# A change to a kernel

A Trainium2 kernel in Tile for eight cores. Each change is traced through the code before it is run; then its result is given, and at the end why.

## The inputs

From the reference program:

~~~python
D_MODEL = 1024
BATCH = 1
SEQ = 2048
DEPTH = 1
DEC_BATCH = 1
DEC_SEQ = 256
PAST_LEN = 128
MIX_WIDTH = D_MODEL
FNET_WIDTH = D_MODEL // 2
FNET_GROUPS = 4
FNET_GROUP_DIM = FNET_WIDTH // FNET_GROUPS
RET_WIDTH = MIX_WIDTH - FNET_WIDTH
RET_HEADS = 4
RET_HEAD_DIM = RET_WIDTH // RET_HEADS
D_FF = 4 * D_MODEL
CHUNK = 128
ROPE_BASE = 10000.0
EPS = 1e-6
N_MOD = 6
IN_WIDTH = FNET_WIDTH + 4 * RET_WIDTH
SPLITS = (FNET_WIDTH, FNET_WIDTH + RET_WIDTH, FNET_WIDTH + 2 * RET_WIDTH, FNET_WIDTH + 3 * RET_WIDTH)
DECAY_OFFSET_FWD = 0.0
DECAY_OFFSET_BWD = 0.5
kernel_name = "hymba_fnet_retnet_adaln_encoder"
_drawn_inputs = setup_float32
def setup_float32(seed: int = 0) -> dict:
    key = jax.random.key(0)
    ks = jax.random.split(key, 16)
    f32 = jnp.float32
    nrm = lambda k, shape, s: jax.random.normal(k, shape, f32) * s
    return {
        "x_prompt": nrm(ks[0], (BATCH, SEQ, D_MODEL), 1.0),
        "x_sample": nrm(ks[1], (DEC_BATCH, DEC_SEQ, D_MODEL), 1.0),
        "c_prompt": nrm(ks[2], (BATCH, D_MODEL), 1.0),
        "c_sample": nrm(ks[3], (DEC_BATCH, D_MODEL), 1.0),
        "ada_w": nrm(ks[4], (DEPTH, D_MODEL, N_MOD * D_MODEL), 0.5 * D_MODEL ** -0.5),
        "ada_b": nrm(ks[5], (DEPTH, N_MOD * D_MODEL), 0.02),
        "norm_mix": 1.0 + nrm(ks[6], (DEPTH, D_MODEL), 0.02),
        "w_in": nrm(ks[7], (DEPTH, D_MODEL, IN_WIDTH), D_MODEL ** -0.5),
        "w_fnet": nrm(ks[8], (DEPTH, FNET_GROUPS, FNET_GROUP_DIM, FNET_GROUP_DIM), FNET_GROUP_DIM ** -0.5),
        "w_out": nrm(ks[9], (DEPTH, MIX_WIDTH, D_MODEL), MIX_WIDTH ** -0.5),
        "norm_mlp": 1.0 + nrm(ks[10], (DEPTH, D_MODEL), 0.02),
        "w_mlp_in": nrm(ks[11], (DEPTH, D_MODEL, D_FF), D_MODEL ** -0.5),
        "w_mlp_out": nrm(ks[12], (DEPTH, D_FF, D_MODEL), D_FF ** -0.5),
        "norm_final": 1.0 + nrm(ks[13], (D_MODEL,), 0.02),
    }
def setup_float32(seed=0):
    import zlib
    import numpy as np
    out = dict(_drawn_inputs(seed))
    spreads = {}
    factors = {'norm_mix': 8.0, 'norm_mlp': 6.355, 'norm_final': 2.75}
    for name, (base, spread) in spreads.items():
        noise = np.random.default_rng([zlib.crc32(name.encode()), seed]).standard_normal(out[name].shape)
        drawn = base * np.exp(spread * noise) if base else spread * noise
        out[name] = __import__('jax').numpy.asarray(drawn.astype(out[name].dtype))
    for name, factor in factors.items():
        out[name] = (out[name] * factor).astype(out[name].dtype)
    return out
def setup_inputs():
    return {k: jnp.asarray(v).astype(jnp.bfloat16) for k, v in setup_float32(0).items()}
~~~

## The kernel

This version passes the check below. Parts that the changes do not touch are left out, as marked.

~~~python
import math
import numpy as np
import ml_dtypes
import concourse.bass as bass
import concourse.tile as tile
from concourse import mybir
from concourse.libnrt import PhysicalAddress, get_dma_mask_from_physical, logical_to_physical_core_id
BF = mybir.dt.bfloat16
F32 = mybir.dt.float32
ACT = mybir.ActivationFunctionType
ALU = mybir.AluOpType
AX = mybir.AxisListType
SP_, SS_ = 2048, 256
D = 1024
EPS = 1e-6
GROUPS = [list(range(8))]
_AX8 = ("core_a", "core_b", "hbm")
def input_shard_spec():
    return {
        "x_sample": (None, _AX8, None),
    }
def _bf(a):
    return np.ascontiguousarray(np.asarray(a, np.float32)).astype(ml_dtypes.bfloat16)
def _tables():
    T = {}
# ... lines 26 to 47 left out
    def rot(pos):
        ang = pos[..., None] * inv
        c, s = np.cos(ang), np.sin(ang)
        return np.stack([np.concatenate([c, c], -1), np.concatenate([-s, s], -1)], -2)
# ... lines 52 to 81 left out
def kernel(tc, ins, outs):
    nc = tc.nc
    T = {k: nc.inline_tensor(v, name="tab_" + k) for k, v in _tables().items()}
    V, S, G, PE = nc.vector, nc.scalar, nc.gpsimd, nc.tensor
    MULT, ADD, SUB = ALU.mult, ALU.add, ALU.subtract
    DEP = mybir.DependencyInfo(mybir.DependencyClass.Sync, mybir.DependencyReason.DATA)
    SCHED = mybir.DependencyInfo(mybir.DependencyClass.NoSync, mybir.DependencyReason.SCHED_ONLY)
    triggers = []
    def exchange(pairs, stream, after=None, **pat):
        outs_ = [o for o, _ in pairs]
        with tc.collective(replica_groups=GROUPS, shared_outs=outs_, sems=1, stream=stream) as cc:
            (recv,) = cc.sems
            inc = 0
            for o, i in pairs:
                inc += cc.remote_dma_broadcast_einops(o, i, remote_sem=recv, **pat)
                if after is not None:
                    tc.add_manual_dep(cc.last_trigger.ins, after.ins.name, DEP)
                if triggers:
                    tc.add_manual_dep(cc.last_trigger.ins, triggers[-1].ins.name, SCHED)
                triggers.append(cc.last_trigger)
            cc.wait_inc(recv, inc, acquire=outs_)
    def route(arm, rank):
        mine = arm.logical % 8
        node = arm.node_id_4
        me = logical_to_physical_core_id(arm.logical, node)
        peer = logical_to_physical_core_id(arm.logical - mine + rank, node)
        pa = PhysicalAddress.from_phys(peer, node_id=node)
        return pa.pnc, pa.rid, get_dma_mask_from_physical(me, peer)
    def to_rank0(pairs, bufs):
        count = len(pairs(1))
        with tc.collective(replica_groups=GROUPS, shared_outs=bufs, sems=count, stream="out") as cc:
            for arm in tc.SwitchCoreId([mybir.EngineType.Pool], n=128):
                mine = arm.logical % 8
                if mine == 0:
                    cc.wait_entry_barrier(synchronizes=bufs)
                    inc = 0
                    for r in range(1, 8):
                        me = logical_to_physical_core_id(arm.logical, arm.node_id_4)
                        peer = logical_to_physical_core_id(arm.logical + r, arm.node_id_4)
                        inc += get_dma_mask_from_physical(peer, me).bit_count()
                    for recv, (o, _, whole) in zip(cc.sems, pairs(1)):
                        cc.wait_inc(recv, inc, acquire=[whole])
                else:
                    pnc, rid, mask = route(arm, 0)
                    for recv, (o, i, _) in zip(cc.sems, pairs(mine)):
                        cc.remote_dma(o, i, remote_sem=recv, pid=pnc, routing_id=rid, dma_engine_mask=mask)
    bulk = []
    def load(out, in_, after=None, lag=2):
        d = nc.sync.dma_start(out=out, in_=in_)
        if after is not None:
            tc.add_manual_dep(d.ins, after.ins.name, DEP)
        if len(bulk) >= lag:
            tc.add_manual_dep(d.ins, bulk[-lag].ins.name, DEP)
        bulk.append(d)
        return d
    ORD = {mybir.EngineType.PE, mybir.EngineType.DVE, mybir.EngineType.Activation, mybir.EngineType.SP}
    with (tc.sbuf_pool(name="A", bufs=1) as A, tc.psum_pool(name="ps", bufs=1) as PSP,
          tc.manual_schedule(engines=ORD)):
        def mm(shape=(128, 512), dt=F32):
            return PSP.tile(list(shape), dt, name="mm", tag="mm", bufs=5)
        def trp(shape):
            return PSP.tile(list(shape), BF, name="tr", tag="tr", bufs=2)
        def small(shape):
            return PSP.tile(list(shape), F32, name="sm", tag="sm", bufs=1)
        def sb(name, shape, dt=BF, tag=None, bufs=1):
            return A.tile(list(shape), dt, name=name, tag=tag or name, bufs=bufs)
        def ring(name, shape=(128, 8, 512)):
            return A.tile(list(shape), BF, name=name, tag="w", bufs=11)
        def sl(name):
            return T[name][bass.ds(pid, 1)].squeeze(0)
        adaw = ins["ada_w"][0].rearrange("(k p) n -> p k n", p=128)
        winv = ins["w_in"][0].rearrange("(k p) n -> p k n", p=128)
# ... lines 154 to 158 left out
        S.preload_act_table_set("silu_and_others")
        win = [None] * 5
        win[0] = ring("win0")
        S.dma_start(out=win[0][:, 0:8:4, :], in_=winv[:, 0:8:4, 0:512])
        S.dma_start(out=craw[0:8, :], in_=ins["c_prompt"][0].rearrange("(k p) -> k p", p=128))
        S.dma_start(out=craw[8:16, :], in_=ins["c_sample"][0].rearrange("(k p) -> k p", p=128))
        graw = sb("graw", (56, 128))
        graw2 = sb("graw2", (16, 128))
        pid = nc.sync.partition_id()
        G.memset(identb[:], 0.0)
        G.affine_select(out=identb[:], in_=identb[:], compare_op=ALU.not_equal, fill=1.0, base=0,
                        pattern=[[-1, 128]], channel_multiplier=1)
        nc.sync.dma_start(out=adaA[:], in_=adaw[:, :, bass.ds(pid * 256, 256)])
        nc.sync.dma_start(out=xp[:, 0, :], in_=ins["x_prompt"][0][bass.ds(pid * 128, 128), :])
        nc.sync.dma_start(out=xp[:, 1, :], in_=ins["x_prompt"][0][bass.ds(pid * -128 + 1920, 128), :])
        nc.sync.dma_start(out=graw[8:56, :], in_=ins["ada_b"][0].rearrange("(k p) -> k p", p=128))
        nc.sync.dma_start(out=graw[0:8, :], in_=ins["norm_mix"][0].rearrange("(k p) -> k p", p=128))
        nc.sync.dma_start(out=xsm[:], in_=ins["x_sample"][0])
        load(win[0][:, 1:8:4, :], winv[:, 1:8:4, 0:512])
        eps = sb("eps", (128, 1), F32)
        V.memset(eps[:], EPS)
        onesb = sb("onesb", (128, 512))
        V.memset(onesb[:], 1.0)
        cT = sb("cT", (128, 8, 2, 32))
        V.memset(cT[:], 0.0)
        ssq = sb("ssq", (128, 5), F32)
        V.memset(ssq[:], 1.0)
        def warm(n, tag="mm", bufs=5):
            pw = PSP.tile([128, 512], F32, name="pw", tag=tag, bufs=bufs)
            for _ in range(n):
                PE.matmul(pw[:], lhsT=onesb[:, 0:128], rhs=onesb[:], start=True, stop=True)
        warm(8)
        csil = sb("csil", (16, 128))
        junk = sb("junk", (128, 1024), tag="rsq", bufs=2)
# ... lines 193 to 196 left out
        V.tensor_copy(cT[:, :, :, 0], pc[:].rearrange("p (c k) -> p k c", c=2))
        def mods_mm(wt, n, nm):
            pm = small([128, n])
            for k in range(8):
                for q in range(4):
                    PE.matmul(pm[q * 32:(q + 1) * 32, :], lhsT=cT[:, k, q // 2, :],
                              rhs=wt[:, k, (q % 2) * n:(q % 2 + 1) * n],
                              start=(k == 0), stop=(k == 7), skip_group_check=True)
            mo = sb("mo" + nm, (128, n))
            last = (S.copy if nm == "B" else V.tensor_copy)(mo[:], pm[:])
            mg = sb("mg" + nm, (4, 8, n), tag="st" if nm == "A" else "adaA")
            exchange([(mg[:], mo[0:128:32, :])], "m" + nm, repeat="R q f -> S q R f")
            return mg, last
        def mods_t(mg, n, bT, nm, pool=None):
            z = n // 128
            pt = pool((128, 8, z, 4), BF) if pool else trp([128, 8, z, 4])
            for r in range(8):
                for i in range(z):
                    PE.transpose(pt[:, r, i, :], mg[:, r, i * 128:(i + 1) * 128], identb[0:4, 0:4])
            mt = sb("mt" + nm, (128, 16 * z, 2), F32)
            for c in range(2):
                V.tensor_tensor(mt[:, :, c].rearrange("p (r h i) -> p r h i", r=8, h=2),
                                pt[:, :, :, 2 * c:2 * c + 2].rearrange("p r i h -> p r h i"),
                                bT.rearrange("p (r h i) -> p r h i", r=8, h=2), ADD)
            return mt
        xT = sb("xT", (128, 8, 288))
        hT = sb("hT", (128, 8, 288))
        dg = sb("dg", (128, 2, 128), tag="rt1", bufs=2)
        xns = sb("xns", (32, 1024), tag="xns")
        rawT = []
        def raw_t(t):
            pt = mm((128, 8, 128), BF)
            for k in range(8):
                PE.transpose(pt[:, k, :], xp[:, t, k * 128:(k + 1) * 128], identb[:])
            rawT.append(pt)
        junk2 = sb("junk2", (128, 1024), tag="rsq", bufs=2)
        lnv = sb("lnv", (128, 3), F32)
        rstd = sb("rstd", (128, 3), F32)
        def rst(t, P=128):
            S.activation(lnv[0:P, t:t + 1], ssq[0:P, t:t + 1], ACT.Ln, bias=eps[0:P, :], scale=1.0 / D)
            S.activation(rstd[0:P, t:t + 1], lnv[0:P, t:t + 1], ACT.Exp, scale=-0.5)
        mgA, moA = mods_mm(adaA, 128, "A")
        gT = sb("gT", (128, 72), F32)
        for a in (2, 3):
            load(win[0][:, a:8:4, :], winv[:, a:8:4, 0:512], after=moA, lag=9)
        raw_t(0)
        xt_ = [mm((128, 2, 2, 128)) for _ in range(4)]
        warm(2, "tr", 2)
        pg = trp((128, 56))
        PE.transpose(pg[:], graw[:], identb[0:56, 0:56])
        for t in range(2):
            V.scalar_tensor_tensor(junk2[:, 0:512], xp[:, t, 0:512], 1.0, xp[:, t, 0:512], MULT, MULT,
                                   accum_out=ssq[:, t:t + 1])
            S.activation(junk[:, 512:1024], xp[:, t, 512:1024], ACT.Square, accum_out=ssq[:, 3 + t:4 + t])
        V.tensor_tensor(ssq[:, 0:2], ssq[:, 0:2], ssq[:, 3:5], ADD)
        S.activation(lnv[:, 0:2], ssq[:, 0:2], ACT.Ln, bias=eps[:], scale=1.0 / D)
        S.activation(rstd[:, 0:2], lnv[:, 0:2], ACT.Exp, scale=-0.5)
        V.tensor_copy(gT[:, 0:56], pg[:])
        S.copy(xT[:, :, 0:128], rawT[0][:])
        warm(2, "tr", 2)
        mtA = mods_t(mgA, 128, gT[:, 8:24], "A")
        for t in range(2):
            V.tensor_scalar(dg[:, t, :], identb[:], rstd[:, t:t + 1], None, MULT)
        warm(1, "tr", 2)
        G1 = sb("G1", (128, 8, 2), F32)
        V.scalar_tensor_tensor(G1[:], mtA[:, 8:16, :], 1.0, gT[:, 0:8].unsqueeze(2).to_broadcast([128, 8, 2]), ADD, MULT)
        for b in (0, 2, 1, 3):
            for t in range(2):
                for k in range(2):
                    f0 = (2 * b + k) * 128
                    PE.matmul(xt_[b][:, k, t, :], lhsT=xp[:, t, f0:f0 + 128], rhs=dg[:, t, :], start=True, stop=True)
        def mod1(eng, dst, src, k, c):
            if eng is S:
                S.activation(dst, src, ACT.Identity, bias=mtA[:, k, c:c + 1], scale=G1[:, k, c:c + 1])
            else:
                V.tensor_scalar(dst, src, G1[:, k, c:c + 1], mtA[:, k, c:c + 1], MULT, ADD)
        for k in (0, 4, 1, 5, 2, 6, 3, 7):
            mod1(S if k >= 4 else V, hT[:, k, 0:256], xt_[k // 2][:, k % 2].rearrange("p t i -> p (t i)"), k, 0)
        S.activation(junk[0:32, :], xsm[:], ACT.Square, accum_out=ssq[0:32, 2:3])
        rst(2, 32)
        V.tensor_scalar(xns[:], xsm[:], rstd[0:32, 2:3], None, MULT)
        win1a = []
        def loadw(i, lag=2):
            win[i] = ring(f"win{i}")
            for a in range(2):
                d = load(win[i][:, a * 4:a * 4 + 4, :], winv[:, a * 4:a * 4 + 4, i * 512:(i + 1) * 512],
                         lag=lag if a == 0 else 2)
                if i == 1:
                    win1a.append(d)
        def cst(name, shape, dt=BF, src=None):
            t = sb("c_" + name, shape, dt)
            nc.sync.dma_start(out=t[:], in_=src if src is not None else T[name][:])
            return t
        loadw(2, 4)
        rot = cst("rot", (128, 2, 2, 128), src=sl("rot"))
        rots = cst("rots", (32, 2, 128), src=sl("rots"))
        zeta = cst("zeta", (128, 2, 2, 4), src=sl("zeta"))
        nc.sync.dma_start(out=graw2[0:8, :], in_=ins["norm_mlp"][0].rearrange("(k p) -> k p", p=128))
        nc.sync.dma_start(out=graw2[8:16, :], in_=ins["norm_final"][:].rearrange("(k p) -> k p", p=128))
        zetaf = sb("zetaf", (128, 8), F32)
        V.tensor_copy(zetaf[:].rearrange("p (t h) -> p t h", t=2), zeta[:, :, 1, :])
        loadw(3)
        gam = cst("gam", (128, 1), F32, src=sl("gam"))
        cs = cst("cs", (128, 2, 128))
        wf = cst("wf", (128, 4, 128), src=ins["w_fnet"][0].rearrange("g c d -> c g d"))
        loadw(1)
        loadw(4)
        dft_ = ring("dft", (128, 4096))
        load(dft_[:, 0:2080], sl("dft"))
        dft = dft_[:, 0:2080].rearrange("p (c f) -> p c f", c=8)
        mxt = ring("mxt", (128, 4096))
        load(mxt[:, 0:512], T["mask"][:].rearrange("p h i -> p (h i)"))
        load(mxt[:, 512:2560], sl("xi"), lag=3)
        mask = mxt[:, 0:512].rearrange("p (h i) -> p h i", h=4)
        xi = mxt[:, 512:2560].rearrange("p (a h i) -> p a h i", a=2, h=4)
        dfts = cst("dfts", (128, 2, 64), src=sl("dfts"))
        masks = cst("masks", (128, 256), src=sl("masks"))
        adaB = ring("adaB", (128, 8, 512))
        for a in range(2):
            load(adaB[:, a * 4:a * 4 + 4, :], adaw[:, a * 4:a * 4 + 4, bass.ds(pid * 512 + 2048, 512)])
        woutv = ins["w_out"][0].rearrange("(k p) n -> p k n", p=128)
        wout, wout_loads = [], []
        for i in range(2):
            wout.append(ring(f"wout{i}"))
            for a in range(2):
                wout_loads.append((wout[i][:, a * 4:a * 4 + 4, :], woutv[:, a * 4:a * 4 + 4, i * 512:(i + 1) * 512]))
# ... lines 323 to 327 left out
        def proj(i, t):
            ps = mm()
            for j, k in enumerate((0, 4, 1, 5, 2, 6, 3, 7)):
                PE.matmul(ps[:], lhsT=hT[:, k, t * 128:(t + 1) * 128], rhs=win[i][:, k, :],
                          start=(j == 0), stop=(j == 7))
            return ps
        def rotary(dst, src, cosb, sina, sinb, P, nm, E=V, ops=None):
            t1 = sb("rt1" + nm, (P, 4, 128), tag="rt1", bufs=2)
            t2 = sb("rt2" + nm, (P, 4, 2, 64), tag="rt2", bufs=2)
            s4 = src.rearrange("p (h z d) -> p h z d", h=4, z=2)
            todo = [
                (t1[:], src.rearrange("p (h d) -> p h d", h=4), cosb.unsqueeze(1).to_broadcast([P, 4, 128]), MULT),
                (t2[:, :, 0, :], s4[:, :, 1, :], sina.unsqueeze(1).to_broadcast([P, 4, 64]), MULT),
                (t2[:, :, 1, :], s4[:, :, 0, :], sinb.unsqueeze(1).to_broadcast([P, 4, 64]), MULT),
                (dst, t1[:].rearrange("p h d -> p (h d)"), t2[:].rearrange("p h z d -> p (h z d)"), ADD)]
            for args in todo:
                if ops is None:
                    E.tensor_tensor(*args)
                else:
                    ops.append(lambda args=args: E.tensor_tensor(*args))
        ug = sb("ug", (128, 8, 2, 512), tag="big")
        S.copy(u[:, 0, :], proj(0, 0)[:])
        raw_t(1)
        S.copy(u[:, 1, :], proj(0, 1)[:])
        pt2 = trp([128, 8, 32])
        for k in range(8):
            PE.transpose(pt2[:, k, :], xns[:, k * 128:(k + 1) * 128], identb[0:32, 0:32])
        exchange([(ug[:], u[:])], "u", after=win1a[0], repeat="R p t f -> S p R t f")
        for k in range(8):
            mod1(V, hT[:, k, 256:288], pt2[:, k, :], k, 1)
        for t in range(2):
            raw = sb(f"rawk{t}", (128, 512), tag="raw", bufs=2)
            S.copy(raw[:], proj(2, t)[:])
            rotary(kr[:, t, :], raw[:], rot[:, t, 0, :], rot[:, t, 1, 0:64], rot[:, t, 1, 64:128], 128, f"k{t}")
            if t == 1:
                S.copy(xT[:, :, 128:256], rawT[1][:])
        pt = trp([128, 8, 32])
        for k in range(8):
            PE.transpose(pt[:, k, :], xsm[:, k * 128:(k + 1) * 128], identb[0:32, 0:32])
        S.copy(xT[:, :, 256:288], pt[:])
        pg = trp([128, 16])
        PE.transpose(pg[:], graw2[:], identb[0:16, 0:16])
        V.tensor_copy(gT[:, 56:72], pg[:])
        vz = sb("vz", (128, 2, 2, 512), tag="xp")
        for t in range(2):
            S.copy(v[:, t, :], proj(3, t)[:])
            V.tensor_tensor(vz[:, t, 0, :].rearrange("p (h e) -> p h e", h=4),
                            v[:, t, :].rearrange("p (h e) -> p h e", h=4),
                            zeta[:, t, 0, :].unsqueeze(2).to_broadcast([128, 4, 128]), MULT)
            for h in range(4):
                S.activation(vz[:, t, 1, h * 128:(h + 1) * 128], v[:, t, h * 128:(h + 1) * 128], ACT.Copy,
                             scale=zetaf[:, t * 4 + h:t * 4 + h + 1])
        rawq = [sb(f"rawq{t}", (128, 512), tag="raw", bufs=2) for t in range(2)]
        def rotary_ops(t):
            ops = []
            rotary(qr[:, t, :], rawq[t][:], rot[:, t, 0, :], rot[:, t, 1, 0:64], rot[:, t, 1, 64:128], 128, f"q{t}",
                   ops=ops)
            return ops
        def rotary_q(t):
            for op in rotary_ops(t):
                op()
# ... lines 389 to 393 left out
        def uo_op(c):
            V.tensor_tensor(ulo[:, c], ulo[:, c], uhi[:, c], SUB)
# ... lines 396 to 435 left out
        rotary(sp[:, 3, :], raws[:, 1, :], rots[:, 0, :], rots[:, 1, 0:64], rots[:, 1, 64:128], 32, "qs", G)
        def qk_t(src):
            pt = trp([128, 4, 2, 128])
            for t in range(2):
                for h in range(4):
                    PE.transpose(pt[:, h, t, :], src[:, t, h * 128:(h + 1) * 128], identb[:])
            return pt
        kTs = sb("kTs", (128, 4, 2, 128), tag="raws")
        qTs = sb("qTs", (128, 4, 32))
        def sample_t():
            pt = trp([128, 4, 2, 128])
            for jc in range(2):
                for h in range(4):
                    PE.transpose(pt[:, h, jc, :], sgv[:, jc, 1, h * 128:(h + 1) * 128], identb[:])
            S.copy(kTs[:], pt[:])
            pt = trp([128, 4, 32])
            for h in range(4):
                PE.transpose(pt[:, h, :], sp[:, 3, h * 128:(h + 1) * 128], identb[0:32, 0:32])
            S.copy(qTs[:], pt[:])
        kT = sb("kT", (128, 4, 2, 128), tag="rsq", bufs=2)
        qT = sb("qT", (128, 4, 256))
        cdw = sb("cdw", (128, 3, 4, 128))
        pkt = qk_t(kr)
        pcd = []
        for i in range(2):
            pcd.append(mm())
            PE.matmul(pcd[i][:], lhsT=cs[:, i, :], rhs=wf[:].rearrange("c g d -> c (g d)"), start=True, stop=True)
        S.preload_act_table_set("silu_and_others")
        S.copy(kT[:], pkt[:])
        pid_a = nc.partition_id(engines=[mybir.EngineType.SP, mybir.EngineType.Activation])
        sgl = sb("sgl", (128, 4, 288))
        for m in range(4):
            ps = mm()
            for k in range(8):
                PE.matmul(ps[:, 0:288], lhsT=win[4][:, k, m * 128:(m + 1) * 128], rhs=hT[:, k, :],
                          start=(k == 0), stop=(k == 7))
            S.activation(sgl[:, m, :], ps[:, 0:288], ACT.Silu)
            if m < 2:
                S.copy(cdw[:, m].rearrange("p g d -> p (g d)"), pcd[m][:])
            if m == 1:
                pqt = qk_t(qr)
                S.copy(qT[:].rearrange("p h (t i) -> p h t i", t=2), pqt[:])
            if m == 2:
                S.activation(cdw[:, 2].rearrange("p g d -> p (g d)"), pcd[1][:], ACT.Copy, scale=-1.0)
        S.preload_act_table_set("natural_log_exp_and_others")
        for i, (o, src) in enumerate(wout_loads):
            load(o, src, after=scan_op if i == 0 else None)
        wmiv = ins["w_mlp_in"][0].rearrange("(k p) n -> p k n", p=128)
        wmov = ins["w_mlp_out"][0].rearrange("(k p) n -> p k n", p=128)
        wmi, wmo = [], []
        for i in range(8):
            wmi.append(ring(f"wmi{i}"))
            load(wmi[i][:], wmiv[:, :, i * 512:(i + 1) * 512])
        for i in range(8):
            wmo.append(ring(f"wmo{i}", (128, 4, 1024)))
            load(wmo[i][:], wmov[:, i * 4:(i + 1) * 4, :])
        mixT = sb("mixT", (128, 8, 288))
        qx = sb("qx", (128, 2, 4, 256), tag="xp")
        for dr in range(2):
            (G if dr else V).tensor_tensor(qx[:, dr], qT[:], xi[:, dr], MULT)
        def rnorm_a(ps, P, nm):
            sq = sb("rsq" + nm, (P, 512), F32, tag="rsq", bufs=2)
            S.activation(sq[:], ps[0:P, :], ACT.Square)
            s1 = sb("rs1" + nm, (P, 4), F32, tag="rs1", bufs=3)
            V.tensor_reduce(s1[:], sq[:].rearrange("p (h e) -> p h e", h=4), AX.X, ADD)
            return ps, P, nm, s1
        def rnorm_b(st_):
            ps, P, nm, s1 = st_
            s2 = sb("rs2" + nm, (P, 4), F32, tag="rs2", bufs=3)
            S.activation(s2[:], s1[:], ACT.Ln, bias=eps[0:P, :], scale=1.0 / 128)
            s3 = sb("rs3" + nm, (P, 4), F32, tag="rs3", bufs=3)
            S.activation(s3[:], s2[:], ACT.Exp, scale=-0.5)
            rn = sb("rn" + nm, (P, 4, 128), tag="rn", bufs=3)
            V.tensor_tensor(rn[:], ps[0:P, :].rearrange("p (h e) -> p h e", h=4),
                            s3[:].unsqueeze(2).to_broadcast([P, 4, 128]), MULT)
            return rn
        PQ = sb("PQ", (128, 2304))
        PQ0, PQ1 = (PQ[:, t * 1024:t * 1024 + 1024].rearrange("p (g z k) -> p g z k", g=4, z=2) for t in range(2))
        PQs = PQ[:, 2048:2304].rearrange("p (g z k) -> p g z k", g=4, z=2)
        def fnet_half(ps, g, par):
            for c in range(8):
                PE.matmul(ps[:, par * 130:(par + 1) * 130], lhsT=(ulo if par else ue)[:, c, g * 128:(g + 1) * 128],
                          rhs=dft[:, c, par * 130:(par + 1) * 130], start=(c == 0), stop=(c == 7))
        def fnet_evac(ps, g):
            f = ps[:, 0:260].rearrange("p (a z m) -> p z m a", a=2, z=2)
            S.copy(PQ0[:, g].rearrange("p z (m a) -> p z m a", a=2), f[:, :, 0:64, :])
            base = ps[:, 0:260]
            src = bass.AP(base.tensor, base.offset + 64, [list(base.ap[0]), [65, 2], [-1, 64], [129, 2]])
            V.tensor_copy(PQ1[:, g].rearrange("p z (n a) -> p z n a", a=2), src)
        def fnet_dft(g):
            ps = mm()
            fnet_half(ps, g, 0)
            fnet_half(ps, g, 1)
            fnet_evac(ps, g)
        def fnet_sample():
            ps = mm((128, 4, 2, 32))
            for g in range(4):
                for jc in range(2):
                    PE.matmul(ps[:, g].rearrange("p z k -> p (z k)"), lhsT=sgv[:, jc, 0, g * 128:(g + 1) * 128],
                              rhs=dfts[:, jc, :], start=(jc == 0), stop=(jc == 1))
            S.copy(PQs, ps[:])
        def fnet_w(g):
            ps = mm()
            for lo, hi, src, w in ((0, 128, PQ0, 1), (128, 256, PQ1, 2), (256, 288, PQs, 1)):
                for z in range(2):
                    PE.matmul(ps[:, lo:hi], lhsT=cdw[:, w if z else 0, g, :], rhs=src[:, g, z, :],
                              start=(z == 0), stop=(z == 1))
            S.copy(mixT[:, g, :], ps[:, 0:288])
# ... lines 544 to 550 left out
        def uo_half(g):
            fnet_half(psf[g], g, 1)
            fnet_evac(psf[g], g)
# ... lines 554 to 557 left out
        mgB, _ = mods_mm(adaB, 256, "B")
        pss = PSP.tile([128, 2, 4, 32], F32, name="pss", tag="tr", bufs=2)
# ... lines 560 to 580 left out
        def rn_t(rn, P, lo):
            pt = trp([128, 4, P])
            for h in range(4):
                PE.transpose(pt[:, h, :], rn[:, h, :], identb[0:P, 0:P])
            V.tensor_tensor(mixT[:, 4:8, lo:lo + P], pt[:], sgl[:, :, lo:lo + P], MULT)
        ps = mm()
# ... lines 587 to 599 left out
        G2 = sb("G2", (128, 8, 2), F32)
        V.scalar_tensor_tensor(G2[:], mtB[:, 16:24, :], 1.0, gT[:, 56:64].unsqueeze(2).to_broadcast([128, 8, 2]), ADD, MULT)
        for g in range(2, 4):
            fnet_w(g)
        rn2 = rnorm_b(rss)
        gdiag = sb("gdiag", (128, 8, 128), tag="u")
        def parts(lo, hi):
            if lo < 256:
                yield lo, min(hi, 256), 0
            if hi > 256:
                yield max(lo, 256), hi, 1
        def resid(dst, ps, base, gate, m, lo, hi):
            for a, b, c in parts(lo, hi):
                V.scalar_tensor_tensor(dst[:, m, a:b], ps[:, a - lo:b - lo], gate[:, m, c:c + 1], base[:, m, a:b],
                                       MULT, ADD)
        x1T = sb("x1T", (128, 8, 288), tag="hT")
        x2T = sb("x2T", (128, 8, 288), tag="PQ")
        h2T = sb("h2T", (128, 8, 288), tag="ue")
        aT = sb("aT", (128, 32, 288), tag="big")
        ys = []
        korder = [0, 1, 4, 5, 6, 7, 2, 3]
        fill = []
        def flush(n=99):
            for _ in range(min(n, len(fill))):
                fill.pop(0)()
        def w_out(lo, hi, first=None):
            n = hi - lo
            box = []
            pre = {}
            def some(m, js):
                if m not in pre:
                    pre[m] = mm()
                for j in js:
                    k = korder[j]
                    PE.matmul(pre[m][:, 0:n], lhsT=wout[m // 4][:, k, (m % 4) * 128:(m % 4 + 1) * 128],
                              rhs=mixT[:, k, lo:hi], start=(j == 0), stop=(j == 7))
            for m in range(8):
                some(m, range(8))
                if first and m == 4:
                    first()
                ps = pre[m]
                flush(2 if len(fill) > 3 else 0)
                resid(x1T, ps, xT, gt1, m, lo, hi)
                sq = sb(f"sq{lo}{m}", (128, n), tag="sq", bufs=4)
                (V if lo == 0 else G).tensor_tensor(sq[:], x1T[:, m, lo:hi], x1T[:, m, lo:hi], MULT)
                def stat(sq=sq, m=m):
                    if m == 0:
                        box.append(small([128, n]))
                    PE.matmul(box[0][:], lhsT=onesb[:, 0:128], rhs=sq[:], start=(m == 0), stop=(m == 7))
                fill.append(stat)
            def norm():
                ln = sb(f"ln{lo}", (128, n), F32, tag="ln", bufs=2)
                S.activation(ln[:], box[0][:], ACT.Ln, bias=eps[:], scale=1.0 / D)
                rs = sb(f"rs{lo}", (128, n), tag="rs", bufs=2)
                S.activation(rs[:], ln[:], ACT.Exp, scale=-0.5)
                tmp = sb(f"tmp{lo}", (128, 8, n), tag="s4a")
                box.append(tmp)
                V.tensor_tensor(tmp[:], x1T[:, :, lo:hi], rs[:].unsqueeze(1).to_broadcast([128, 8, n]), MULT)
            def mod(k):
                for a, b, c in parts(lo, hi):
                    if lo == 0 and k % 4 != 2:
                        S.activation(h2T[:, k, a:b], box[1][:, k, a - lo:b - lo], ACT.Identity,
                                     bias=sh2[:, k, c:c + 1], scale=G2[:, k, c:c + 1])
                    else:
                        V.tensor_scalar(h2T[:, k, a:b], box[1][:, k, a - lo:b - lo], G2[:, k, c:c + 1],
                                        sh2[:, k, c:c + 1], MULT, ADD)
            fill.append(norm)
            for k in range(8):
                fill.append(lambda k=k: mod(k))
        def mlp_in(lo, hi, m0, m1):
            n = hi - lo
            for m in range(m0, m1):
                ps = mm()
                for k in range(8):
                    PE.matmul(ps[:, 0:n], lhsT=wmi[m // 4][:, k, (m % 4) * 128:(m % 4 + 1) * 128],
                              rhs=h2T[:, k, lo:hi], start=(k == 0), stop=(k == 7))
                rl = sb(f"rl{lo}{m}", (128, n), tag="rl", bufs=3)
                S.activation(rl[:], ps[:, 0:n], ACT.Relu)
                V.tensor_tensor(aT[:, m, lo:hi], rl[:], rl[:], MULT)
                flush(2)
        def mlp_out(lo, hi, nm):
# ... lines 681 to 683 left out
            for m in range(8):
                ps = mm()
                for k in range(32):
# ... lines 687 to 690 left out
                    if m == 0 and k == 24:
                        flush()
                resid(x2T, ps, x1T, gt2, m, lo, hi)
                V.tensor_tensor(sqo[:, m, :], x2T[:, m, lo:hi], x2T[:, m, lo:hi], MULT)
                def stat(m=m):
                    if m == 0:
                        box.append(small([n, 1]))
                    PE.matmul(box[0][:], lhsT=sqo[:, m, :], rhs=onesb[:, 0:1], start=(m == 0), stop=(m == 7))
                fill.append(stat)
            def half(h):
                py = PSP.tile([n, 512], F32, name="py", tag="tr", bufs=2)
                for k in range(4):
                    PE.matmul(py[:, k * 128:(k + 1) * 128], lhsT=x2T[:, h * 4 + k, lo:hi], rhs=gdiag[:, h * 4 + k, :],
                              start=True, stop=True)
                return py
            def fin():
                ln = sb(f"fl{nm}", (n, 1), F32)
                S.activation(ln[:], box[0][:], ACT.Ln, bias=eps[0:n, :], scale=1.0 / D)
                rs = sb(f"fr{nm}", (n, 1), F32)
                S.activation(rs[:], ln[:], ACT.Exp, scale=-0.5)
                y = sb(f"y{nm}", (n, 2, 512), tag={"a": "st", "b": "pso", "c": "kr"}[nm])
                py = [half(0), half(1)]
                S.activation(y[:, 0, :], py[0][:], ACT.Copy, scale=rs[:])
                V.tensor_scalar(y[:, 1, :], py[1][:], rs[:], None, MULT)
                ys.append((y, lo, hi))
            fill.append(fin)
        def late_t():
            rn_t(rn2, 32, 256)
        w_out(0, 128, late_t)
        w_out(128, 288)
        mlp_in(0, 128, 0, 12)
        for k in range(8):
            fill.append(lambda k=k: V.tensor_scalar(gdiag[:, k, :], identb[:], gT[:, 64 + k:65 + k], None, MULT))
        mlp_in(128, 288, 0, 12)
        mlp_in(0, 288, 12, 32)
        flush()
        mlp_out(0, 128, "a")
        mlp_out(128, 240, "b")
        mlp_out(240, 288, "c")
        flush()
        ga = [ring(f"ga{h}") for h in range(2)]
        gb = [ring("gb0"), sb("gb1", (128, 8, 512), tag="ue")]
        gc = sb("gc", (128, 3, 1024), tag="sg_")
        ya, yb, yc = (y for y, _, _ in ys)
        def pairs(r):
            out = []
            for h in range(2):
                out.append((ga[h][:, r, :], ya[:, h, :], ga[h][:, 1:8, :]))
            for h in range(2):
                out.append((gb[h][0:112, 7 - r, :], yb[:, h, :], gb[h][0:112, 0:7, :]))
            for h in range(2):
                hs = slice(h * 512, h * 512 + 512)
                p0 = 16 * (7 - r)
                out.append((gc[p0:p0 + 16, 0, hs], yc[0:16, h, :], gc[:, 0, hs]))
                q = 32 * (r % 4)
                out.append((gc[q:q + 32, 1 + r // 4, hs], yc[16:48, h, :], gc[:, 1:3, hs]))
            return out
        to_rank0(pairs, [ga[0][:], ga[1][:], gb[0][:], gb[1][:], gc[:]])
        oa = outs[0][0][0:1024, :].rearrange("(r q) d -> q r d", q=128)
        ob = outs[0][0][1024:2048, :].rearrange("(r q) d -> q r d", q=128)
        oc = outs[0][0][1024:2048, :].rearrange("(r q) d -> r q d", q=128)
        o1 = outs[1][0]
        def last_store(eng, h):
            hs = slice(h * 512, h * 512 + 512)
            return [eng.dma_start(out=oc[0:7, 112:128, hs], in_=gc[0:112, 0, hs]),
                    eng.dma_start(out=o1[32:128, hs], in_=gc[32:128, 1, hs]),
                    eng.dma_start(out=o1[128:256, hs], in_=gc[:, 2, hs])]
        with tc.If(pid_a == 0):
            nc.sync.dma_start(out=oa[:, 0, :], in_=ya[:].rearrange("p h f -> p (h f)"))
            for h in range(2):
                nc.sync.dma_start(out=oa[:, 1:8, h * 512:h * 512 + 512], in_=ga[h][:, 1:8, :])
            nc.sync.dma_start(out=ob[0:112, 7, :], in_=yb[:].rearrange("p h f -> p (h f)"))
            for h in range(2):
                gbd = nc.sync.dma_start(out=ob[0:112, 0:7, h * 512:h * 512 + 512], in_=gb[h][0:112, 0:7, :])
            nc.sync.dma_start(out=outs[0][0][2032:2048, :], in_=yc[0:16].rearrange("p h f -> p (h f)"))
            nc.sync.dma_start(out=o1[0:32, :], in_=yc[16:48].rearrange("p h f -> p (h f)"))
            last_store(nc.sync, 0)
            for d in last_store(S, 1):
                tc.add_manual_dep(d.ins, gbd.ins.name, DEP)
~~~

## The check

Each version is built for the chip and then run in the instruction-level simulator with its race detector on. The run must end, and the outputs must be finite and agree with the reference within bounds. A version can fail by a data race, a semaphore race, a deadlock, NaN or inf, wrong values, a read of memory that it has not written, or a refusal by the build. The simulator fills memory that was never written with NaN and refuses most reads of bytes that still belong to an earlier tile. Tile gives a tile its slot at its first write; tiles of one tag take their slots in the order in which the code first writes them, while other ready work may be reordered; a deadlock over slots is found when the kernel is built.

## Change 1, to the kernel above

~~~diff
--- before.py
+++ after.py
@@ -174,7 +174,10 @@
         nc.sync.dma_start(out=graw[8:56, :], in_=ins["ada_b"][0].rearrange("(k p) -> k p", p=128))
         nc.sync.dma_start(out=graw[0:8, :], in_=ins["norm_mix"][0].rearrange("(k p) -> k p", p=128))
         nc.sync.dma_start(out=xsm[:], in_=ins["x_sample"][0])
-        load(win[0][:, 1:8:4, :], winv[:, 1:8:4, 0:512])
+        cs = sb("c_cs", (128, 2, 128))
+        nc.sync.dma_start(out=cs[:], in_=T["cs"][:])
+        wf = sb("c_wf", (128, 4, 128))
+        nc.sync.dma_start(out=wf[:], in_=ins["w_fnet"][0].rearrange("g c d -> c g d"))
         eps = sb("eps", (128, 1), F32)
         V.memset(eps[:], EPS)
         onesb = sb("onesb", (128, 512))
@@ -225,7 +228,7 @@
         xns = sb("xns", (32, 1024), tag="xns")
         rawT = []
         def raw_t(t):
-            pt = mm((128, 8, 128), BF)
+            pt = PSP.tile([128, 8, 128], BF, name="rawt", tag="sm", bufs=1) if t else mm((128, 8, 128), BF)
             for k in range(8):
                 PE.transpose(pt[:, k, :], xp[:, t, k * 128:(k + 1) * 128], identb[:])
             rawT.append(pt)
@@ -237,7 +240,7 @@
             S.activation(rstd[0:P, t:t + 1], lnv[0:P, t:t + 1], ACT.Exp, scale=-0.5)
         mgA, moA = mods_mm(adaA, 128, "A")
         gT = sb("gT", (128, 72), F32)
-        for a in (2, 3):
+        for a in (1, 2, 3):
             load(win[0][:, a:8:4, :], winv[:, a:8:4, 0:512], after=moA, lag=9)
         raw_t(0)
         xt_ = [mm((128, 2, 2, 128)) for _ in range(4)]
@@ -252,12 +255,17 @@
         S.activation(lnv[:, 0:2], ssq[:, 0:2], ACT.Ln, bias=eps[:], scale=1.0 / D)
         S.activation(rstd[:, 0:2], lnv[:, 0:2], ACT.Exp, scale=-0.5)
         V.tensor_copy(gT[:, 0:56], pg[:])
+        raw_t(1)
         S.copy(xT[:, :, 0:128], rawT[0][:])
         warm(2, "tr", 2)
         mtA = mods_t(mgA, 128, gT[:, 8:24], "A")
         for t in range(2):
             V.tensor_scalar(dg[:, t, :], identb[:], rstd[:, t:t + 1], None, MULT)
-        warm(1, "tr", 2)
+        cdw = sb("cdw", (128, 3, 4, 128))
+        pcd = []
+        for i in range(2):
+            pcd.append(PSP.tile([128, 512], F32, name="pcd", tag="tr", bufs=2))
+            PE.matmul(pcd[i][:], lhsT=cs[:, i, :], rhs=wf[:].rearrange("c g d -> c (g d)"), start=True, stop=True)
         G1 = sb("G1", (128, 8, 2), F32)
         V.scalar_tensor_tensor(G1[:], mtA[:, 8:16, :], 1.0, gT[:, 0:8].unsqueeze(2).to_broadcast([128, 8, 2]), ADD, MULT)
         for b in (0, 2, 1, 3):
@@ -274,7 +282,11 @@
             mod1(S if k >= 4 else V, hT[:, k, 0:256], xt_[k // 2][:, k % 2].rearrange("p t i -> p (t i)"), k, 0)
         S.activation(junk[0:32, :], xsm[:], ACT.Square, accum_out=ssq[0:32, 2:3])
         rst(2, 32)
+        V.tensor_copy(xT[:, :, 128:256], rawT[1][:])
+        V.tensor_copy(cdw[:, 0].rearrange("p g d -> p (g d)"), pcd[0][:])
         V.tensor_scalar(xns[:], xsm[:], rstd[0:32, 2:3], None, MULT)
+        for i in (1, 2):
+            V.tensor_scalar(cdw[:, i].rearrange("p g d -> p (g d)"), pcd[1][:], 1.0 if i == 1 else -1.0, None, MULT)
         win1a = []
         def loadw(i, lag=2):
             win[i] = ring(f"win{i}")
@@ -297,8 +309,6 @@
         V.tensor_copy(zetaf[:].rearrange("p (t h) -> p t h", t=2), zeta[:, :, 1, :])
         loadw(3)
         gam = cst("gam", (128, 1), F32, src=sl("gam"))
-        cs = cst("cs", (128, 2, 128))
-        wf = cst("wf", (128, 4, 128), src=ins["w_fnet"][0].rearrange("g c d -> c g d"))
         loadw(1)
         loadw(4)
         dft_ = ring("dft", (128, 4096))
@@ -347,7 +357,6 @@
                     ops.append(lambda args=args: E.tensor_tensor(*args))
         ug = sb("ug", (128, 8, 2, 512), tag="big")
         S.copy(u[:, 0, :], proj(0, 0)[:])
-        raw_t(1)
         S.copy(u[:, 1, :], proj(0, 1)[:])
         pt2 = trp([128, 8, 32])
         for k in range(8):
@@ -359,8 +368,6 @@
             raw = sb(f"rawk{t}", (128, 512), tag="raw", bufs=2)
             S.copy(raw[:], proj(2, t)[:])
             rotary(kr[:, t, :], raw[:], rot[:, t, 0, :], rot[:, t, 1, 0:64], rot[:, t, 1, 64:128], 128, f"k{t}")
-            if t == 1:
-                S.copy(xT[:, :, 128:256], rawT[1][:])
         pt = trp([128, 8, 32])
         for k in range(8):
             PE.transpose(pt[:, k, :], xsm[:, k * 128:(k + 1) * 128], identb[0:32, 0:32])
@@ -454,12 +461,7 @@
             S.copy(qTs[:], pt[:])
         kT = sb("kT", (128, 4, 2, 128), tag="rsq", bufs=2)
         qT = sb("qT", (128, 4, 256))
-        cdw = sb("cdw", (128, 3, 4, 128))
         pkt = qk_t(kr)
-        pcd = []
-        for i in range(2):
-            pcd.append(mm())
-            PE.matmul(pcd[i][:], lhsT=cs[:, i, :], rhs=wf[:].rearrange("c g d -> c (g d)"), start=True, stop=True)
         S.preload_act_table_set("silu_and_others")
         S.copy(kT[:], pkt[:])
         pid_a = nc.partition_id(engines=[mybir.EngineType.SP, mybir.EngineType.Activation])
@@ -470,13 +472,9 @@
                 PE.matmul(ps[:, 0:288], lhsT=win[4][:, k, m * 128:(m + 1) * 128], rhs=hT[:, k, :],
                           start=(k == 0), stop=(k == 7))
             S.activation(sgl[:, m, :], ps[:, 0:288], ACT.Silu)
-            if m < 2:
-                S.copy(cdw[:, m].rearrange("p g d -> p (g d)"), pcd[m][:])
             if m == 1:
                 pqt = qk_t(qr)
                 S.copy(qT[:].rearrange("p h (t i) -> p h t i", t=2), pqt[:])
-            if m == 2:
-                S.activation(cdw[:, 2].rearrange("p g d -> p (g d)"), pcd[1][:], ACT.Copy, scale=-1.0)
         S.preload_act_table_set("natural_log_exp_and_others")
         for i, (o, src) in enumerate(wout_loads):
             load(o, src, after=scan_op if i == 0 else None)
@@ -638,15 +636,20 @@
                 if first and m == 4:
                     first()
                 ps = pre[m]
-                flush(2 if len(fill) > 3 else 0)
+                flush(2 if len(fill) > 3 else 1 if m == 6 else 0)
                 resid(x1T, ps, xT, gt1, m, lo, hi)
-                sq = sb(f"sq{lo}{m}", (128, n), tag="sq", bufs=4)
+                sq = sb(f"sq{lo}{m}", (128, n), tag="sq", bufs=5)
                 (V if lo == 0 else G).tensor_tensor(sq[:], x1T[:, m, lo:hi], x1T[:, m, lo:hi], MULT)
-                def stat(sq=sq, m=m):
-                    if m == 0:
+                if m % 4 == 0:
+                    acc = sq
+                else:
+                    G.tensor_tensor(acc[:], acc[:], sq[:], ADD)
+                def stat(sq=acc, m=m):
+                    if m == 3:
                         box.append(small([128, n]))
-                    PE.matmul(box[0][:], lhsT=onesb[:, 0:128], rhs=sq[:], start=(m == 0), stop=(m == 7))
-                fill.append(stat)
+                    PE.matmul(box[0][:], lhsT=onesb[:, 0:128], rhs=sq[:], start=(m == 3), stop=(m == 7))
+                if m % 4 == 3:
+                    fill.append(stat)
             def norm():
                 ln = sb(f"ln{lo}", (128, n), F32, tag="ln", bufs=2)
                 S.activation(ln[:], box[0][:], ACT.Ln, bias=eps[:], scale=1.0 / D)
@@ -710,8 +713,9 @@
                 S.activation(rs[:], ln[:], ACT.Exp, scale=-0.5)
                 y = sb(f"y{nm}", (n, 2, 512), tag={"a": "st", "b": "pso", "c": "kr"}[nm])
                 py = [half(0), half(1)]
-                S.activation(y[:, 0, :], py[0][:], ACT.Copy, scale=rs[:])
-                V.tensor_scalar(y[:, 1, :], py[1][:], rs[:], None, MULT)
+                for a, b in (((0, 256), (256, 512)) if nm == "c" else ((0, 512),)):
+                    S.activation(y[:, 0, a:b], py[0][:, a:b], ACT.Copy, scale=rs[:])
+                    V.tensor_scalar(y[:, 1, a:b], py[1][:, a:b], rs[:], None, MULT)
                 ys.append((y, lo, hi))
             fill.append(fin)
         def late_t():
@@ -738,23 +742,22 @@
                 out.append((ga[h][:, r, :], ya[:, h, :], ga[h][:, 1:8, :]))
             for h in range(2):
                 out.append((gb[h][0:112, 7 - r, :], yb[:, h, :], gb[h][0:112, 0:7, :]))
-            for h in range(2):
-                hs = slice(h * 512, h * 512 + 512)
-                p0 = 16 * (7 - r)
-                out.append((gc[p0:p0 + 16, 0, hs], yc[0:16, h, :], gc[:, 0, hs]))
-                q = 32 * (r % 4)
-                out.append((gc[q:q + 32, 1 + r // 4, hs], yc[16:48, h, :], gc[:, 1:3, hs]))
+            p0 = 16 * (r - 1)
+            for q in (0, 2, 1, 3):
+                qs = slice(q * 256, q * 256 + 256)
+                out.append((gc[p0:p0 + 16, :, qs],
+                            yc[:].rearrange("(a i) h f -> i a (h f)", a=3)[:, :, qs], gc[0:112, :, qs]))
             return out
         to_rank0(pairs, [ga[0][:], ga[1][:], gb[0][:], gb[1][:], gc[:]])
         oa = outs[0][0][0:1024, :].rearrange("(r q) d -> q r d", q=128)
         ob = outs[0][0][1024:2048, :].rearrange("(r q) d -> q r d", q=128)
         oc = outs[0][0][1024:2048, :].rearrange("(r q) d -> r q d", q=128)
         o1 = outs[1][0]
-        def last_store(eng, h):
-            hs = slice(h * 512, h * 512 + 512)
-            return [eng.dma_start(out=oc[0:7, 112:128, hs], in_=gc[0:112, 0, hs]),
-                    eng.dma_start(out=o1[32:128, hs], in_=gc[32:128, 1, hs]),
-                    eng.dma_start(out=o1[128:256, hs], in_=gc[:, 2, hs])]
+        def last_store(eng, q):
+            qs = slice(q * 256, q * 256 + 256)
+            return [eng.dma_start(out=oc[6::-1, 112:128, qs], in_=gc[0:112, 0, qs]),
+                    eng.dma_start(out=o1[32:256, qs].rearrange("(r a i) d -> r i a d", r=7, a=2),
+                                  in_=gc[0:112, 1:3, qs])]
         with tc.If(pid_a == 0):
             nc.sync.dma_start(out=oa[:, 0, :], in_=ya[:].rearrange("p h f -> p (h f)"))
             for h in range(2):
@@ -762,8 +765,9 @@
             nc.sync.dma_start(out=ob[0:112, 7, :], in_=yb[:].rearrange("p h f -> p (h f)"))
             for h in range(2):
                 gbd = nc.sync.dma_start(out=ob[0:112, 0:7, h * 512:h * 512 + 512], in_=gb[h][0:112, 0:7, :])
-            nc.sync.dma_start(out=outs[0][0][2032:2048, :], in_=yc[0:16].rearrange("p h f -> p (h f)"))
-            nc.sync.dma_start(out=o1[0:32, :], in_=yc[16:48].rearrange("p h f -> p (h f)"))
+            for d in ([S.dma_start(out=outs[0][0][2032:2048, :], in_=yc[0:16].rearrange("p h f -> p (h f)")),
+                       S.dma_start(out=o1[0:32, :], in_=yc[16:48].rearrange("p h f -> p (h f)"))]
+                      + last_store(S, 2) + last_store(S, 3)):
+                tc.add_manual_dep(d.ins, gbd.ins.name, SCHED)
             last_store(nc.sync, 0)
-            for d in last_store(S, 1):
-                tc.add_manual_dep(d.ins, gbd.ins.name, DEP)
+            last_store(nc.sync, 1)
~~~

### Trace

1. The diff, hunk by hunk.
   - Startup: the early `load` of `win[0][:, 1:8:4, :]` goes; the `c_cs` and `c_wf` loads move up on the sync queue.
   - `raw_t`: for `t=1` the tile takes tag `sm` (one bank) instead of `mm`.
   - The loop `(2, 3)` becomes `(1, 2, 3)`, all after `moA`.
   - `raw_t(1)` moves before the `xT` copy; `warm(1, "tr", 2)` becomes two `pcd` matmuls in tag `tr`; `cdw` is created early.
   - Vector copies fill `xT[:, :, 128:256]` and `cdw[:, 0..2]`; the old `cs`/`wf` loads, `raw_t(1)`, Scalar copies and `pcd` matmuls go.
   - `w_out`: new `flush` count, `sq` bufs 4 to 5, partial sums on GPSIMD into `acc`, `stat` queued only at m=3 and m=7.
   - `fin`: for "c" the scaling is split in column halves.
   - `pairs`: four column quarters of `gc` with a rearranged `yc`; the stores are reshaped and redistributed.

2. win0. Does any quarter of `win[0]` go unloaded? The Scalar queue loads `0:8:4`; the loop now gives a=1, 2, 3. All eight k are covered before `proj(0, 0)`. The bulk list holds three entries after the loop, as it did with one plus two, so later lags index the same positions. `moA` needs `adaA` and `cT`, neither behind these loads. This closes on those lines.

3. Tag `sm`, one slot. Order in the printed code: `pm` of mods A, then `rawt`, then later users such as `pm` of mods B. `pm` A is last read by the Vector copy into `moA`, emitted inside `mods_mm(adaA, ...)`, before `raw_t(1)`. `rawt` is 8 x 128 bf16 = 2048 bytes, one bank. Its reader `V.tensor_copy(xT[:, :, 128:256], rawT[1][:])` waits for nothing that PE does after a later `sm` tile. The slot hands over without a cycle. The left-out lines 389 to 435 could hold another `sm` user, which would still come after this reader.

4. Tag `tr`, two slots. Order: warm tile, `pg`, warm tile, `mods_t` tile, `pcd0`, `pcd1`, `pt2`. `pcd0` replaces the second warm tile, which has no reader. `pcd1` replaces the `mods_t` tile, read by the two Vector adds already emitted. `pt2` needs `pcd0` freed, which is the Vector copy into `cdw[:, 0]`. Vector reaches it after its `mod1` instructions, fed by `xt_` matmuls that PE issues before `pt2`. No loop of waits forms.

5. cdw values. `cdw[:, 0]` is `pcd[0]`, `cdw[:, 1]` is `pcd[1]` times 1.0, `cdw[:, 2]` times -1.0: the same three as before. VectorE may read fp32 PSUM and write bf16 SBUF, with one PSUM tensor input each. `cs` and `wf` are written by their DMAs before the matmuls in code order. Clean.

6. Partial sums in `w_out`. Does `stat` bind the right tile? At m=0 `acc = sq`; at m=1, 2, 3 GPSIMD adds into it; `stat(sq=acc, m=m)` binds that tile at m=3. At m=4 a new `acc` begins, bound at m=7. `start=(m == 3)` and `stop=(m == 7)` bracket two matmuls into one `box[0]`. With five slots, m=5 needs a slot that an earlier tile has left; the last reader of m=0's tile is the m=3 `stat`. In the first call that `stat` is emitted at m=6 by `flush(1)`, after m=5's `sq` is written: a question of slots for the next step.

7. Slots of `sq`, first call: m=0 to m=4 fill five slots. m=1's tile is released after its GPSIMD add. m=5 can therefore take the slot of m=1 if any free slot serves, and m=0 is not needed. On a strict rotation m=5 would wait for a PE matmul emitted at m=6, behind PE work for m=6 that does not itself need m=5's square; Vector order would place m=5's square before m=6's `resid`, and PE has several `mm` banks, so PE reaches the `stat`. Neither reading hangs on the printed lines.

8. The `fill` queue. `fill = []` stands right before `w_out`, and `late_t` queues nothing. The conditional reads as 2 if the length exceeds 3, else 1 at m=6, else 0; it runs before the append.
   First call, lo=0: m=0 to 3 pop 0; m=3 appends `stat3` (length 1). m=6 pops `stat3` (0). m=7 pops 0, appends `stat7` (1). Then `norm` and `mod0` to `mod7`: length 10.
   Second call, lo=128: m=0, length 10, pops `stat7`, `norm` (8). m=1 pops `mod0`, `mod1` (6). m=2 pops `mod2`, `mod3` (4). m=3, length 4, pops `mod4`, `mod5` (2), then appends its own `stat3` (3). m=4 and m=5, length 3, pop 0. m=6 pops 1: `mod6` (2). m=7, length 2, pops 0 and appends its `stat7` (3). Its `norm` and eight mods bring it to 12.
   The head of the queue is still `mod7` of lo=0.

9. Who writes `h2T[:, 7, 0:128]` before it is read? The next call is `mlp_in(0, 128, 0, 12)`. For m=0 it emits eight matmuls with `rhs=h2T[:, k, lo:hi]`, k=0 to 7, and only afterwards reaches `flush(2)`. The k=7 matmul reads `h2T[:, 7, 0:128]`, whose only writer, the Scalar `mod(7)` of lo=0, is emitted by that later `flush(2)`. A dependency follows emission order, so the write merely waits for the read.
   As a check on the old code: a `stat` per m leaves 13 entries after the first call, and the second pops two at every m (lengths 13, 12, 11, 10, 9, 8, 7, 6), 16 in all, covering the 13. The new code pops 9 where 10 are required.

10. What those bytes hold. `h2T` has tag `ue`, a slot used earlier by the DFT operand `ue`, and was given its slot by `mod0`. Row 7 starts at 7 x 288 x 2 = 4032 bytes and was not written under `h2T`. They are old `ue` bytes, so the read is refused.

11. `fin` and the tail. The "c" split covers columns 0:256 and 256:512 on both engines. In `pairs`, p0 = 16 x (r - 1) runs 0 to 96, so rows 0:112 are filled; r=1 lands at 0 and `oc[6::-1]` maps it to index 6, which is 7 - r. `o1` row 32 + 32(r - 1) + 16a + i matches the old 32r. The pair count stays 8.

12. The source `yc[:].rearrange("(a i) h f -> i a (h f)", a=3)` steps 16 partitions in a non-leading dim. The Trainium skill's DMA page ("DMA: Bandwidth & Descriptors") says the DGE takes the partition from dim 0 only, so such an SBUF pattern mis-addresses. How `remote_dma` lowers it is not printed, so this remains a possible second fault, met later than step 9.

13. Weighing. The read in step 9 is certain on every schedule: PE order is fixed by the code and the writer is emitted after the reader. The possible fault of step 12 lies at the end of the kernel. The forecast is a read of bytes of `h2T` not yet written under that tile.

Verdict before the run: it reads memory that it has not written, or goes out of bounds (chance of passing: 4 in 100).

### Result

The version was refused by the build.

~~~text
AssertionError: expected contiguous dims after the partition dim: ap=[[1024, 16], [16384, 3], [1, 256]]
~~~

## Trying a fix

Step 12 names it: `[16384, 3]` is `a`, sixteen 1024-element rows of `yc`, between `[1024, 16]` and `[1, 256]`. The destination's three planes are not contiguous either. Each quarter needs separate contiguous sends and their summed count. Step 9's late `mod(7)` also needs a flush at m=7.

~~~diff
--- before.py
+++ after.py
@@ -120,10 +120,11 @@
                         peer = logical_to_physical_core_id(arm.logical + r, arm.node_id_4)
                         inc += get_dma_mask_from_physical(peer, me).bit_count()
-                    for recv, (o, _, whole) in zip(cc.sems, pairs(1)):
-                        cc.wait_inc(recv, inc, acquire=[whole])
+                    for recv, (moves, whole) in zip(cc.sems, pairs(1)):
+                        cc.wait_inc(recv, inc * len(moves), acquire=[whole])
                 else:
                     pnc, rid, mask = route(arm, 0)
-                    for recv, (o, i, _) in zip(cc.sems, pairs(mine)):
-                        cc.remote_dma(o, i, remote_sem=recv, pid=pnc, routing_id=rid, dma_engine_mask=mask)
+                    for recv, (moves, _) in zip(cc.sems, pairs(mine)):
+                        for o, i in moves:
+                            cc.remote_dma(o, i, remote_sem=recv, pid=pnc, routing_id=rid, dma_engine_mask=mask)
     bulk = []
     def load(out, in_, after=None, lag=2):
@@ -637,5 +638,5 @@
                     first()
                 ps = pre[m]
-                flush(2 if len(fill) > 3 else 1 if m == 6 else 0)
+                flush(2 if len(fill) > 3 else 1 if m >= 6 else 0)
                 resid(x1T, ps, xT, gt1, m, lo, hi)
                 sq = sb(f"sq{lo}{m}", (128, n), tag="sq", bufs=5)
@@ -740,12 +741,14 @@
             out = []
             for h in range(2):
-                out.append((ga[h][:, r, :], ya[:, h, :], ga[h][:, 1:8, :]))
+                out.append(([(ga[h][:, r, :], ya[:, h, :])], ga[h][:, 1:8, :]))
             for h in range(2):
-                out.append((gb[h][0:112, 7 - r, :], yb[:, h, :], gb[h][0:112, 0:7, :]))
-            p0 = 16 * (r - 1)
+                out.append(([(gb[h][0:112, 7 - r, :], yb[:, h, :])], gb[h][0:112, 0:7, :]))
+            p0 = 16 * (7 - r)
+            p1 = 32 * (r % 4)
             for q in (0, 2, 1, 3):
                 qs = slice(q * 256, q * 256 + 256)
-                out.append((gc[p0:p0 + 16, :, qs],
-                            yc[:].rearrange("(a i) h f -> i a (h f)", a=3)[:, :, qs], gc[0:112, :, qs]))
+                fs = slice(q % 2 * 256, q % 2 * 256 + 256)
+                out.append(([(gc[p0:p0 + 16, 0, qs], yc[0:16, q // 2, fs]),
+                             (gc[p1:p1 + 32, 1 + r // 4, qs], yc[16:48, q // 2, fs])], gc[:, :, qs]))
             return out
         to_rank0(pairs, [ga[0][:], ga[1][:], gb[0][:], gb[1][:], gc[:]])
@@ -756,7 +759,7 @@
         def last_store(eng, q):
             qs = slice(q * 256, q * 256 + 256)
-            return [eng.dma_start(out=oc[6::-1, 112:128, qs], in_=gc[0:112, 0, qs]),
-                    eng.dma_start(out=o1[32:256, qs].rearrange("(r a i) d -> r i a d", r=7, a=2),
-                                  in_=gc[0:112, 1:3, qs])]
+            return [eng.dma_start(out=oc[0:7, 112:128, qs], in_=gc[0:112, 0, qs]),
+                    eng.dma_start(out=o1[32:128, qs], in_=gc[32:128, 1, qs]),
+                    eng.dma_start(out=o1[128:256, qs], in_=gc[:, 2, qs])]
         with tc.If(pid_a == 0):
             nc.sync.dma_start(out=oa[:, 0, :], in_=ya[:].rearrange("p h f -> p (h f)"))
~~~

Every send is now one partition range with one contiguous run, placed as in the passing kernel, and each quarter's wait counts both sends. The semaphores stay eight. At m=7 of the second `w_out`, `mod(7)` is emitted before `mlp_in` reads its row. The remaining risks are the doubled count on a shared semaphore, the scheduling edges across queues in the `If`, and the new PSUM slot order, none of which the refused build proved. Chance of passing: 69 in 100.

The patched version passed the check.

The pass confirms that the split sends are accepted and that the doubled counts agree; the patched version was not run on a chip. It cures the fault for the check, but gives up the single send per quarter, the 16-row layout of `gc` and the two-store form. The m=7 `flush` was not tested alone, so the pass does not prove that step 9's fault would have stopped the build or run.

## Why change 1 failed

The deciding rule comes from the assertion: after its partition dim, the SBUF source of a `remote_dma` must be one contiguous run. The pairs in the message are those of the `yc` source; no message shows whether the destination `gc[p0:p0+16, :, qs]` would have been refused too. The Trainium skill's "DMA: Bandwidth & Descriptors" adds that the DGE takes the partition of an SBUF pattern from dim 0 only. The old sources, such as `yc[0:16, h, :]`, had one such run. Step 9 has a rule of its own: a write emitted after a read of the same bytes cannot supply that read.

On a chip. The build refuses this version, so no program exists and nothing reaches a chip.

The trace in hindsight. Step 12 reached the right operand and the right page, then left it open because "How `remote_dma` lowers it is not printed". Writing out its [step, count] pairs would have made it the first suspect. The page says that such a pattern builds and mis-addresses; here the builder refused it.

Step 13 ranked by position: "The possible fault of step 12 lies at the end of the kernel". A refused operand stops the build before any instruction runs, so that order was wrong, and so was step 12's "met later than step 9".

Steps 8 and 9 recount correctly: 10 entries, 9 pops, `mod7` left behind. No run met that fault by itself. In the patched version the second call pops 2, 2, 2, 2, 0, 0, 1 and 1, which makes 10.

Step 11 closed `oc[6::-1]` on values alone, without asking whether such a slice is accepted. The message does not reach it, and the patched version no longer contains it.

To carry over. When a change merges several remote sends into one, write out the [step, count] pairs of the SBUF source, whether it is rearranged or only sliced, and check that no dim after the first steps partitions or leaves a gap. Rank an operand that the builder may refuse ahead of any fault that needs a run.
